# A change to a kernel

A Trainium2 kernel in Tile. Each change is traced through the code before it is run; then its result is given, and at the end why.

## The inputs

From the reference program:

~~~python
D_MODEL = 1024
BATCH = 1
SEQ = 256
DEPTH = 2
CHUNK = 64
LEFT_CHUNKS = 8
BAND = (LEFT_CHUNKS + 1) * CHUNK
HEAD_DIM = 64
N_HEADS_A = 8
N_HEADS_C = 8
WIDTH_A = N_HEADS_A * HEAD_DIM
WIDTH_C = N_HEADS_C * HEAD_DIM
POOL_WINDOWS = (2, 4, 8, 16)
N_POOL_GROUPS = 4
POOL_GROUP_DIM = 128
WIDTH_B = N_POOL_GROUPS * POOL_GROUP_DIM
REL_CLIP = 128
N_REL = 2 * REL_CLIP + 1
N_BRANCHES = 3
D_FF = 2816
Q_BLOCK = 128
N_MOD = 9
EPS = 1e-6
NEG_INF = -1e30
SPLIT_SIZES = (WIDTH_A, WIDTH_A, WIDTH_A, WIDTH_B, WIDTH_C, WIDTH_C, WIDTH_C, N_HEADS_C, N_BRANCHES * D_MODEL)
D_IN = sum(SPLIT_SIZES)
SPLIT_POINTS = tuple(int(p) for p in np.cumsum(SPLIT_SIZES)[:-1])
HEADS_PER_GROUP = 8
DILATION_GROUPS = ((128, 1), (512, 4), (2048, 16))
N_GROUPS = len(DILATION_GROUPS)
N_ATTN_HEADS = N_GROUPS * HEADS_PER_GROUP
QKV_WIDTH = N_ATTN_HEADS * HEAD_DIM
ATTN_OUT = HEADS_PER_GROUP * HEAD_DIM
CONV_WIDTH = D_MODEL
CONV_K = 3
NUM_BUCKETS = 32
MAX_DISTANCE = 2048
BLOCK = 128
def setup_inputs(seed=0):
    out = dict(first_inputs(seed))
    for name, value in second_inputs(seed + 1).items():
        if name != "x":
            out[name + "_2"] = value
    return out
def setup_inputs(seed=0):
    import zlib
    import numpy as np
    out = dict(_drawn_inputs(seed))
    spreads = {}
    factors = {'qk_gain': 7.405, 'pool_scale': 3.37}
    for name, (base, spread) in spreads.items():
        noise = np.random.default_rng([zlib.crc32(name.encode()), seed]).standard_normal(out[name].shape)
        drawn = base * np.exp(spread * noise) if base else spread * noise
        out[name] = __import__('jax').numpy.asarray(drawn.astype(out[name].dtype))
    for name, factor in factors.items():
        out[name] = (out[name] * factor).astype(out[name].dtype)
    return out
~~~

## The kernel

This version passes the check below.

~~~python
from contextlib import ExitStack
import numpy as np
import concourse.bass as bass
import concourse.tile as tile
from concourse import mybir
F32 = mybir.dt.float32
F32R = mybir.dt.float32r
I32 = mybir.dt.int32
AF = mybir.ActivationFunctionType
OP = mybir.AluOpType
AX = mybir.AxisListType
P = 128
D = 1024
KT = D // P
DFF = 2816
W1 = 6664
W2 = 9728
NH = 8
HD = 64
EPS = 1e-6
BIG = 1e30
NEG = -1e30
HL = 10
LAG = 7
RAW = 3
NS = 33
SLOT = 520
MM = 5
TP = 3
GE = 2
GK = 8
class Program:
    def __init__(self, tc, ctx, ins, out):
        self.tc, self.nc, self.i, self.out = tc, tc.nc, ins, out
        pool = lambda name, bufs, **kw: ctx.enter_context(tc.tile_pool(name=name, bufs=bufs, **kw))
        self.const = pool("const", 1)
        self.rawp = pool("raw", RAW)
        self.hlp = pool("hl", HL)
        self.slots = pool("slots", NS)
        self.modp = pool("mods", 1)
        self.adap = pool("ada", 2)
        self.smallp = pool("small", 40)
        self.mmp = pool("mm", MM, space=bass.MemoryType.PSUM)
        self.tpp = pool("tp", TP, space=bass.MemoryType.PSUM)
        self.dram = pool("dram", 1, space=bass.MemoryType.DRAM)
        self.n = 0
        self.units = {}
        self.pos = [0, 0]
        self.mods = {}
        self.zi = 0
        self.guard = None
    def name(self, s):
        self.n += 1
        return f"{s}{self.n}"
    def S(self, shape, dt=F32):
        t = self.slots.tile([P, SLOT], dt, tag="s", name=self.name("s"))
        n = int(np.prod(shape))
        ap = t[:, :n]
        if len(shape) == 2:
            ap = ap.rearrange("p (a b) -> p a b", a=shape[0])
        elif len(shape) == 3:
            ap = ap.rearrange("p (a b c) -> p a b c", a=shape[0], b=shape[1])
        return ap
    def small(self, n, dt=F32):
        t = self.smallp.tile([P, 8], dt, tag="m", name=self.name("m"))
        return t[:, :n]
    def mm(self):
        return self.mmp.tile([P, 512], F32, tag="mm", name=self.name("mm"))
    def tp(self):
        return self.tpp.tile([P, 512], F32, tag="tp", name=self.name("tp"))
    def behind(self, ins):
        if self.guard and self.guard[1] <= self.pos[0] < self.guard[2]:
            self.tc.add_manual_dep(ins.ins, self.guard[0].name, mybir.DependencyInfo(
                mybir.DependencyClass.NoSync, mybir.DependencyReason.DATA), reason="behind")
    def half(self, t, spec, a):
        nc = self.nc
        key = self.pos[t]
        self.pos[t] += 1
        if t == 0:
            w, off, ld, k0, nk, c0, n = spec
            if a == 0:
                raw = self.rawp.tile([P, 4 * SLOT], F32, tag="raw", name=self.name("raw"))
                raw = raw[:, :nk * n].rearrange("p (k n) -> p k n", k=nk)
                src = self.i[w]
                nc.sync.dma_start(raw, bass.AP(tensor=src.tensor, offset=src.offset + off + k0 * P * ld + c0,
                                               ap=[[ld, P], [P * ld, nk], [1, n]]))
                self.raw = raw
            h = nk // 2
            sl = self.raw[:, a * h:(a + 1) * h, :]
            hi = self.hlp.tile([P, 2 * SLOT], F32R, tag="hi", name=self.name("hi"))
            lo = self.hlp.tile([P, 2 * SLOT], F32R, tag="lo", name=self.name("lo"))
            hi = hi[:, :h * n].rearrange("p (k n) -> p k n", k=h)
            lo = lo[:, :h * n].rearrange("p (k n) -> p k n", k=h)
            for r in range(h) if n > 256 else range(0, h, 2):
                rs = [slice(r, r + 1)] if n > 256 else [slice(r, r + 2)]
                if n > SLOT:
                    rs = [(slice(r, r + 1), slice(c, c + 512)) for c in range(0, n, 512)]
                for q in rs:
                    q = (slice(None),) + (q if isinstance(q, tuple) else (q,))
                    nc.scalar.copy(hi[q], sl[q])
                    self.behind(nc.vector.tensor_sub(lo[q], sl[q], hi.bitcast(F32)[q]))
            self.units[key] = (spec, a, hi, lo)
        got = self.units[key]
        assert got[0] == spec and got[1] == a
        if t == 1:
            del self.units[key]
        return got[2], got[3]
    def mm3(self, ps, x, wh, wl, start, stop):
        xh, xl = x
        mm = self.nc.tensor.matmul
        mm(ps, xh, wh, start=start, stop=False)
        mm(ps, xh, wl, start=False, stop=False)
        mm(ps, xl, wh, start=False, stop=stop)
    def gemm(self, t, xT, specs, ps, k0=0, nk=None):
        total = sum(s[4] for s in specs)
        done = 0
        for spec in specs:
            n = spec[6]
            for a in range(2):
                yield
                hi, lo = self.half(t, spec, a)
                for r in range(spec[4] // 2):
                    self.mm3(ps[:, :n], xT[done], hi[:, r, :], lo[:, r, :], done == 0, done == total - 1)
                    done += 1
    def gemm_wide(self, t, xT, w, off, ps2, kts, nk):
        for k in kts:
            spec = (w, off, D, k, 2, 0, D)
            for a in range(2):
                yield
                hi, lo = self.half(t, spec, a)
                for j in range(2):
                    c = slice(j * 512, (j + 1) * 512)
                    self.mm3(ps2[j], xT[k + a], hi[:, 0, c], lo[:, 0, c], k + a == 0, k + a == nk - 1)
    @staticmethod
    def cols(w, off, ld, c0, n, nk=KT):
        if n <= 256:
            return [(w, off, ld, k, 8, c0, n) for k in range(0, nk, 8)]
        return [(w, off, ld, k, 4, c0, n) for k in range(0, nk, 4)]
    def transposes(self, srcs):
        p = self.tp()
        for j, s in enumerate(srcs):
            self.nc.tensor.transpose(p[:, j * P:(j + 1) * P], s, self.ident)
        return p[:, :len(srcs) * P].rearrange("p (a b) -> p a b", b=P)
    def hilo(self, src):
        a = src.shape[1]
        hi = self.S([a, P], F32R)
        lo = self.S([a, P], F32R)
        self.nc.scalar.copy(hi, src)
        self.nc.vector.tensor_sub(lo, src, hi.bitcast(F32))
        return [(hi[:, j, :], lo[:, j, :]) for j in range(a)]
    def hilo_T(self, src):
        m = src.shape[1]
        return self.hilo(self.transposes([src[:, j:j + P] for j in range(0, m, P)]))
    def rsqrt(self, ss, n, inv):
        v = self.nc.vector
        ms, y, mh, a = (self.small(n) for _ in range(4))
        v.tensor_scalar(ms, ss, inv, EPS, op0=OP.mult, op1=OP.add)
        v.tensor_scalar(y.bitcast(I32), ms.bitcast(I32), -0.5, float(0x5F3759DF), op0=OP.mult, op1=OP.add)
        v.tensor_scalar(mh, ms, -0.5, None, op0=OP.mult)
        for _ in range(3):
            if n == 1:
                v.tensor_scalar(a, y, mh, y, op0=OP.mult, op1=OP.mult)
            else:
                v.tensor_mul(a, y, y)
                v.tensor_mul(a, a, mh)
            v.scalar_tensor_tensor(y, a, 1.5, y, op0=OP.add, op1=OP.mult)
        return y
    def rstd_x(self, t):
        nc, x = self.nc, self.x[t]
        scr = self.S([512])
        ss = self.small(2)
        for j in range(2):
            nc.scalar.activation(scr, x[:, j * 512:(j + 1) * 512], AF.Square, accum_out=ss[:, j:j + 1])
        s = self.small(1)
        nc.vector.tensor_add(s, ss[:, 0:1], ss[:, 1:2])
        return self.rsqrt(s, 1, 1.0 / D)
    def norm(self, t, A, B):
        nc, x = self.nc, self.x[t]
        r = self.rstd_x(t)
        out = []
        for j in range(2):
            c = slice(j * 512, (j + 1) * 512)
            h = self.S([512])
            nc.vector.scalar_tensor_tensor(h, x[:, c], r, A[:, c], op0=OP.mult, op1=OP.mult)
            last = nc.vector.tensor_add(h, h, B[:, c])
            out += self.hilo_T(h)
        self.guard = (last.ins, self.pos[0] + GE, self.pos[0] + GE + GK)
        return out
    def residual(self, t, ps2, G):
        nc, x = self.nc, self.x[t]
        for j in range(2):
            c = slice(j * 512, (j + 1) * 512)
            d = self.S([512])
            nc.vector.tensor_mul(d, ps2[j], G[:, c])
            nc.vector.tensor_add(x[:, c], x[:, c], d)
    def ada(self, blk, l, v, j):
        nc = self.nc
        w, b, ca = (("w_ada", "b_ada", self.ca[0]), ("ada_w_2", "ada_b_2", self.ca[1]))[blk]
        w, b = self.i[w], self.i[b]
        ld = 9 * D
        c0 = v * D + j * 512
        z = self.z[self.zi % 2]
        self.zi += 1
        nc.gpsimd.dma_start(z[0:1, :], bass.AP(tensor=b.tensor, offset=b.offset + l * ld + c0, ap=[[ld, 1], [1, 512]]))
        part = self.adap.tile([P, 512], F32, tag="part", name=self.name("part"))
        for u in range(2):
            raw = self.rawp.tile([P, 4 * SLOT], F32, tag="raw", name=self.name("raw"))
            raw = raw[:, :2048].rearrange("p (k n) -> p k n", k=4)
            nc.sync.dma_start(raw, bass.AP(tensor=w.tensor, offset=w.offset + (l * D + u * 512) * ld + c0,
                                           ap=[[ld, P], [P * ld, 4], [1, 512]]))
            for k in range(4):
                kt = u * 4 + k
                self.behind(nc.vector.scalar_tensor_tensor(part, raw[:, k, :], ca[:, kt:kt + 1],
                                                           part if kt else z, op0=OP.mult, op1=OP.add))
        hi = self.S([512], F32R)
        lo = self.S([512], F32R)
        nc.scalar.copy(hi, part)
        nc.vector.tensor_sub(lo, part, hi.bitcast(F32))
        ps = self.tp()
        nc.tensor.matmul(ps, self.ones, hi, start=True, stop=False)
        nc.tensor.matmul(ps, self.ones, lo, start=False, stop=True)
        return ps
    def mod(self, sub, what, j):
        nc = self.nc
        blk, l, s = sub
        if j == 0:
            self.mods[sub, what] = self.modp.tile([P, D], F32, tag=what, name=self.name(what))
        dst = self.mods[sub, what][:, j * 512:(j + 1) * 512]
        ps = self.ada(blk, l, 3 * s + {"B": 0, "A": 1, "G": 2}[what], j)
        if what == "A":
            g = self.i[("norm_gain", "norm_g_2")[blk]]
            gb = self.S([512])
            nc.gpsimd.dma_start(gb, bass.AP(tensor=g.tensor, offset=g.offset + (l * 3 + s) * D + j * 512,
                                            ap=[[0, P], [1, 512]]))
            nc.vector.scalar_tensor_tensor(dst, ps, 1.0, gb, op0=OP.add, op1=OP.mult)
        else:
            nc.scalar.mul(dst, ps, 0.5 if what == "G" else 1.0)
    def ffn(self, t, sub):
        nc = self.nc
        blk, l, s = sub
        f = 0 if s == 0 else 1
        sfx = ("", "_2")[blk]
        m = self.mods
        hT = self.norm(t, m[sub, "A"], m[sub, "B"])
        g = []
        gT = {}
        def prep(i):
            n = min(512, DFF - i * 512)
            gT[i] = self.hilo_T(g[i][:, :n])
        off = (l * 2 + f) * D * DFF
        for j in range(6):
            n = min(512, DFF - j * 512)
            pg = self.mm()
            yield from self.gemm(t, hT, self.cols("ffn_w_gate" + sfx, off, DFF, j * 512, n), pg)
            gj = self.S([512])
            nc.scalar.activation(gj[:, :n], pg[:, :n], AF.Silu)
            pu = self.mm()
            yield from self.gemm(t, hT, self.cols("ffn_w_up" + sfx, off, DFF, j * 512, n), pu)
            nc.vector.tensor_mul(gj[:, :n], gj[:, :n], pu[:, :n])
            g.append(gj)
            if j == 4:
                prep(0)
        del hT
        o = [self.mm(), self.mm()]
        off = (l * 2 + f) * DFF * D
        xT = {}
        for i in range(6):
            for kk, pair in enumerate(gT.pop(i)):
                xT[i * 4 + kk] = pair
            if i + 1 < 6:
                prep(i + 1)
            nk = min(4, 22 - i * 4)
            yield from self.gemm_wide(t, xT, "ffn_w_down" + sfx, off, o, range(i * 4, i * 4 + nk, 2), 22)
        self.residual(t, o, m[sub, "G"])
    def heads_T(self, src, scale):
        p = self.transposes([src[:, j * P:(j + 1) * P] for j in range(4)])
        o = self.S([4, P])
        self.nc.scalar.mul(o, p, scale)
        return o
    def head_norm_T(self, ps, gain):
        nc = self.nc
        sq = self.S([512])
        nc.scalar.activation(sq, ps, AF.Square)
        ss = self.small(NH)
        nc.vector.tensor_reduce(ss, sq.rearrange("p (h e) -> p h e", h=NH), axis=AX.X, op=OP.add)
        r = self.rsqrt(ss, NH, 1.0 / HD)
        n = self.S([512])
        nc.vector.tensor_mul(n.rearrange("p (h e) -> p h e", h=NH), ps.rearrange("p (h e) -> p h e", h=NH),
                             r[:, :, None].to_broadcast([P, NH, HD]))
        return self.heads_T(n, gain)
    def head(self, x, h):
        return x[(h % 2) * HD:(h % 2 + 1) * HD, h // 2, :]
    def weigh(self, t, pv, ssum):
        nc = self.nc
        r = self.small(NH)
        nc.vector.reciprocal(r, ssum)
        o = self.S([512])
        nc.vector.tensor_mul(o.rearrange("p (h e) -> p h e", h=NH), pv.rearrange("p (h e) -> p h e", h=NH),
                             r[:, :, None].to_broadcast([P, NH, HD]))
        return self.hilo_T(o)
    def attend(self, t, qT, kT, V, extra, bias):
        nc = self.nc
        nk = t + 1
        g = 4 // nk
        pv = self.tp()
        ssum = self.small(NH)
        nmin = self.small(NH)
        for h0 in [a + b for a in range(0, NH, 2 * g) for b in range(2)]:
            heads = range(h0, h0 + 2 * g, 2)
            ps = self.tp()[:].rearrange("p (h k c) -> p h k c", h=g, k=nk)
            more = extra(h0, g, ps) if extra else []
            for i, (out, lhs, rhs) in enumerate(more):
                nc.tensor.matmul(out, lhs, rhs, start=i == 0, stop=False, skip_group_check=True)
            for hh, h in enumerate(heads):
                for k in range(nk):
                    nc.tensor.matmul(ps[:, hh, k, :], self.head(qT, h), self.head(kT[k], h),
                                     start=not more, stop=True, skip_group_check=True)
            e = self.S([g, nk * P])
            for hh, h in enumerate(heads):
                nc.vector.tensor_tensor_reduce(e[:, hh, :].rearrange("p (k c) -> p k c", k=nk), ps[:, hh], bias(h),
                                               scale=1.0, scalar=BIG, op0=OP.add, op1=OP.min,
                                               accum_out=nmin[:, h:h + 1])
                nc.scalar.activation(e[:, hh, :], e[:, hh, :], AF.Exp, bias=nmin[:, h:h + 1], scale=-1.0,
                                     accum_out=ssum[:, h:h + 1])
            p = self.transposes([e[:, hh, k * P:(k + 1) * P] for hh in range(g) for k in range(nk)])
            pT = self.S([4, P])
            nc.vector.tensor_copy(pT, p)
            for hh, h in enumerate(heads):
                for k in range(nk):
                    nc.tensor.matmul(pv[:, h * HD:(h + 1) * HD], pT[:, hh * nk + k, :],
                                     V[k][:, h * HD:(h + 1) * HD], start=k == 0, stop=k == nk - 1,
                                     skip_group_check=True)
        return self.weigh(t, pv, ssum)
    def toeplitz(self, tab, row0, rows, off, n, nrow, dst):
        self.nc.gpsimd.dma_start(dst, bass.AP(tensor=tab.tensor, offset=tab.offset + row0 * 384 + off,
                                              ap=[[tab.shape[1] - 1, P], [rows * 384, nrow], [1, n]]))
    def evac(self, ps, n=512):
        o = self.S([n])
        self.nc.scalar.copy(o, ps[:, :n])
        return o
    def gate(self, ps):
        e = self.S([512])
        self.nc.scalar.activation(e, ps, AF.Tanh, scale=0.5)
        return e
    def mixer1(self, t, sub):
        nc = self.nc
        _, l, s = sub
        m, sh = self.mods, self.shared
        off = l * D * W1
        hT = self.norm(t, m[sub, "A"], m[sub, "B"])
        cols = lambda c0, n=512: self.cols("w_in", off, W1, c0, n)
        if t == 0:
            sh.clear()
            qg = self.small(4)
            for a in range(2):
                src = self.i["qk_gain"]
                nc.gpsimd.dma_start(qg[a * HD:(a + 1) * HD, :],
                                    bass.AP(tensor=src.tensor, offset=src.offset + l * HD * 4, ap=[[4, HD], [1, 4]]))
            qs = self.small(4)
            nc.vector.tensor_scalar(qs, qg, -(HD ** -0.5), None, op0=OP.mult)
            fb = self.small(8)
            src = self.i["forget_bias"]
            nc.gpsimd.dma_start(fb, bass.AP(tensor=src.tensor, offset=src.offset + l * NH, ap=[[0, P], [1, NH]]))
            pc = self.small(4)
            nc.gpsimd.dma_start(pc, self.i["pool_scale"][l])
            sh.update(qg=qg, qs=qs, fb=fb, pc=pc)
        qg, qs = sh["qg"], sh["qs"]
        ps = {}
        def proj(name, c0, n=512):
            ps[name] = self.mm()
            yield from self.gemm(t, hT, cols(c0, n), ps[name])
        yield from proj("q", 0)
        qT = self.head_norm_T(ps.pop("q"), qs[:, 0:1])
        yield from proj("k", 512)
        sh["kA", t] = self.head_norm_T(ps.pop("k"), qg[:, 1:2])
        if t == 0:
            for a in range(2):
                for b, o in ((0, 256), (1, 128)):
                    d = self.S([4, P])
                    self.toeplitz(self.tab1[l], 4 * a, 1, o, P, 4, d)
                    sh["bias", b, a] = d
                nc.gpsimd.memset(sh["bias", 0, a][0:HD, :, HD:], BIG)
        yield from proj("v", 1024)
        sh["vA", t] = self.evac(ps.pop("v"))
        if t == 0:
            def bias(h):
                return sh["bias", 0, h // 4][:, h % 4, None, :]
        else:
            both = []
            for h in range(NH):
                both.append(None)
            def bias(h):
                if both[h] is None:
                    b = self.S([2, P])
                    nc.scalar.copy(b[:, 0, :], sh["bias", 1, h // 4][:, h % 4, :])
                    nc.scalar.copy(b[:, 1, :], sh["bias", 0, h // 4][:, h % 4, :])
                    both[h] = b
                return both[h]
        yA = self.attend(t, qT, [sh["kA", k] for k in range(t + 1)], [sh["vA", k] for k in range(t + 1)], None, bias)
        yield from proj("q", 2048)
        qT = self.head_norm_T(ps.pop("q"), qs[:, 2:3])
        yield from proj("k", 2560)
        sh["kC", t] = self.head_norm_T(ps.pop("k"), qg[:, 3:4])
        pv, pf = self.mm(), self.mm()
        done = 0
        for spec in [("w_in", off, W1, k, 4, 3072, 520) for k in (0, 4)]:
            for a in range(2):
                yield
                hi, lo = self.half(t, spec, a)
                for r in range(2):
                    self.mm3(pv, hT[done], hi[:, r, :512], lo[:, r, :512], done == 0, done == 7)
                    self.mm3(pf[:, :8], hT[done], hi[:, r, 512:], lo[:, r, 512:], done == 0, done == 7)
                    done += 1
        sh["vC", t] = self.evac(pv)
        z, n0, n1, ls = (self.small(8) for _ in range(4))
        v = nc.vector
        v.tensor_add(z, pf[:, :8], sh["fb"])
        v.scalar_tensor_tensor(n0, z, -1.0, z, op0=OP.mult, op1=OP.min)
        nc.scalar.activation(n1, n0, AF.Exp)
        nc.scalar.activation(n0, n1, AF.Ln, bias=1.0)
        v.scalar_tensor_tensor(ls, z, 0.0, n0, op0=OP.min, op1=OP.subtract)
        lh, ll = self.small(8, F32R), self.small(8, F32R)
        v.tensor_copy(lh, ls)
        v.tensor_sub(ll, ls, lh.bitcast(F32))
        sh["ls", t] = (lh, ll)
        def spread(part, h0, g, tri):
            o = self.S([g, P], F32R)
            nc.vector.tensor_mul(o, part.bitcast(F32)[:, h0:h0 + 2 * g - 1:2, None].to_broadcast([P, g, P]),
                                 tri.bitcast(F32)[:, None, :].to_broadcast([P, g, P]))
            return o
        def extra(h0, g, pt):
            more = []
            own = [sh["ls", t][part][:, h0:h0 + 2 * g - 1:2, None] for part in range(2)]
            for o in own:
                if t == 0:
                    more.append((pt[:, :, 0, :], self.mtri, o.to_broadcast([P, g, P])))
                else:
                    more.append((pt, self.mtri, o[:, :, None, :].to_broadcast([P, g, 2, P])))
            for part in range(2):
                more.append((pt[:, :, t, :], self.ones, spread(sh["ls", t][part], h0, g, self.tri)))
                if t == 1:
                    more.append((pt[:, :, 0, :], self.ones, spread(sh["ls", 0][part], h0, g, self.ntri)))
            return more
        cm = self.causal[:, None, :] if t == 0 else self.causal2
        yC = self.attend(t, qT, [sh["kC", k] for k in range(t + 1)], [sh["vC", k] for k in range(t + 1)], extra,
                         lambda h: cm)
        yield from proj("u", 1536)
        sh["u", t] = self.evac(ps.pop("u"))
        d = self.tp()[:].rearrange("p (g c) -> p g c", g=4)
        bands = []
        for b in ((0,), (2, 1))[t]:
            bt = self.S([4, P])
            nc.gpsimd.dma_start(bt, self.i["bands"][b])
            bands.append(bt)
        for g in range(4):
            for k in range(t + 1):
                nc.tensor.matmul(d[:, g, :], sh["u", k][:, g * P:(g + 1) * P], bands[k][:, g, :],
                                 start=k == 0, stop=k == t, skip_group_check=True)
        dT = self.S([4, P])
        nc.vector.tensor_copy(dT, d)
        wp = self.S([4, P])
        src = self.i["w_pool"]
        nc.gpsimd.dma_start(wp, bass.AP(tensor=src.tensor, offset=src.offset + l * 4 * P * P,
                                        ap=[[P, P], [P * P, 4], [1, P]]))
        y = self.tp()[:].rearrange("p (g c) -> p g c", g=4)
        for g in range(4):
            nc.tensor.matmul(y[:, g, :], wp[:, g, :], dT[:, g, :], start=True, stop=True, skip_group_check=True)
        yB = self.S([4, P])
        nc.vector.tensor_mul(yB, y, sh["pc"][:, :, None].to_broadcast([P, 4, P]))
        yB = self.hilo(yB)
        mT = []
        for j in range(2):
            for n, yT in enumerate((yA, yB, yC)):
                yield from proj("g", 3592 + n * D + j * 512)
                e = self.gate(ps.pop("g"))
                pb = self.mm()
                yield from self.gemm(t, yT, self.cols("w_branch", (l * 3 + n) * 512 * D, D, j * 512, 512, nk=4), pb)
                if n == 0:
                    acc = e
                nc.vector.scalar_tensor_tensor(e, e, 1.0, pb, op0=OP.add, op1=OP.mult)
                if n:
                    nc.vector.tensor_add(acc, acc, e)
            mT += self.hilo_T(acc)
        o = [self.mm(), self.mm()]
        yield from self.gemm_wide(t, mT, "w_out", l * D * D, o, range(0, KT, 2), KT)
        self.residual(t, o, m[sub, "G"])
    def mixer2(self, t, sub):
        nc = self.nc
        _, l, s = sub
        m, sh = self.mods, self.shared
        off = l * D * W2
        hT = self.norm(t, m[sub, "A"], m[sub, "B"])
        if t == 0:
            sh.clear()
            cw = self.const.tile([P, 3, KT], F32, tag=f"cw{l}", name=f"cw{l}")
            nc.gpsimd.dma_start(cw, self.i["conv_w_2"][l])
            sh["cw"] = cw
        ps = {}
        def proj(name, c0):
            ps[name] = self.mm()
            yield from self.gemm(t, hT, self.cols("w_in_2", off, W2, c0, 512), ps[name])
        qT = []
        for g in range(3):
            yield from proj("q", g * 512)
            qT.append(self.heads_T(self.evac(ps.pop("q")), -(HD ** -0.5)))
        for g in range(3):
            yield from proj("k", 1536 + g * 512)
            sh["k", g, t] = self.heads_T(self.evac(ps.pop("k")), 1.0)
        for g in range(3):
            yield from proj("v", 3072 + g * 512)
            sh["v", g, t] = self.evac(ps.pop("v"))
        nk = t + 1
        kw = nk * P
        pv = self.tp()
        nmin = self.small(NH)
        ssum = self.small(NH)
        parts = ((0, 3),) if t == 0 else ((0, 2), (2, 3))
        for h in range(NH):
            es = []
            for i, (g0, g1) in enumerate(parts):
                b = self.S([g1 - g0, kw])
                self.toeplitz(self.tab2, g0 * NH + h, NH, (256, 128)[t], kw, g1 - g0, b)
                p = self.tp()[:, :(g1 - g0) * kw].rearrange("p (g c) -> p g c", c=kw)
                for g in range(g0, g1):
                    for k in range(nk):
                        nc.tensor.matmul(p[:, g - g0, k * P:(k + 1) * P], self.head(qT[g], h),
                                         self.head(sh["k", g, k], h), start=True, stop=True, skip_group_check=True)
                nc.vector.tensor_tensor_reduce(b, p, b, scale=1.0, scalar=nmin[:, h:h + 1] if i else BIG,
                                               op0=OP.add, op1=OP.min, accum_out=nmin[:, h:h + 1])
                es.append(b)
            sums = self.small(2)
            for i, b in enumerate(es):
                nc.scalar.activation(b, b, AF.Exp, bias=nmin[:, h:h + 1], scale=-1.0,
                                     accum_out=sums[:, i:i + 1] if t else ssum[:, h:h + 1])
            if t:
                nc.vector.tensor_add(ssum[:, h:h + 1], sums[:, 0:1], sums[:, 1:2])
            i = 0
            for (g0, g1), b in zip(parts, es):
                blocks = [(g, k) for g in range(g0, g1) for k in range(nk)]
                pT = self.S([len(blocks), P])
                nc.vector.tensor_copy(pT, self.transposes([b[:, g - g0, k * P:(k + 1) * P] for g, k in blocks]))
                for c, (g, k) in enumerate(blocks):
                    nc.tensor.matmul(pv[:, h * HD:(h + 1) * HD], pT[:, c, :],
                                     sh["v", g, k][:, h * HD:(h + 1) * HD], start=i == 0, stop=i == 3 * nk - 1,
                                     skip_group_check=True)
                    i += 1
        del qT
        yA = self.weigh(t, pv, ssum)
        cw = sh["cw"]
        yC = []
        for j in range(2):
            yield from proj("c", 5632 + j * 512)
            u = self.evac(ps.pop("c"))
            yield from proj("h", 6656 + j * 512)
            nc.vector.tensor_mul(u, u, ps.pop("h"))
            tr = self.transposes([u[:, k * P:(k + 1) * P] for k in range(4)])
            uT = self.S([4, P + 2])
            nc.scalar.copy(uT[:, :, 2:], tr)
            if t == 0:
                nc.vector.memset(uT[:, :, :2], 0.0)
                halo = self.small(8).rearrange("p (a b) -> p a b", a=4)
                nc.vector.tensor_copy(halo, uT[:, :, P:])
                sh["halo", j] = halo
            else:
                nc.vector.tensor_copy(uT[:, :, :2], sh["halo", j])
            y = self.S([4, P])
            for k in range(4):
                kt = j * 4 + k
                nc.scalar.mul(y[:, k, :], uT[:, k, 2:], cw[:, 2, kt:kt + 1])
                for i in (1, 0):
                    nc.vector.scalar_tensor_tensor(y[:, k, :], uT[:, k, i:i + P], cw[:, i, kt:kt + 1], y[:, k, :],
                                                   op0=OP.mult, op1=OP.add)
            yield from proj("b", 4608 + j * 512)
            cb = self.evac(ps.pop("b"))
            nc.vector.tensor_mul(y, y, self.transposes([cb[:, k * P:(k + 1) * P] for k in range(4)]))
            yC += self.hilo(y)
        mT = []
        for j in range(2):
            acc = None
            for c0, yT, w, nkt in ((8704, yA, "w_attn_out_2", 4), (7680, yC, "w_conv_out_2", 8)):
                yield from proj("g", c0 + j * 512)
                e = self.gate(ps.pop("g"))
                pb = self.mm()
                yield from self.gemm(t, yT, self.cols(w, l * nkt * P * D, D, j * 512, 512, nk=nkt), pb)
                nc.vector.scalar_tensor_tensor(e, e, 1.0, pb, op0=OP.add, op1=OP.mult)
                if acc is None:
                    acc = e
                else:
                    nc.vector.tensor_add(acc, acc, e)
            mT += self.hilo_T(acc)
        o = [self.mm(), self.mm()]
        yield from self.gemm_wide(t, mT, "w_o_2", l * D * D, o, range(0, KT, 2), KT)
        self.residual(t, o, m[sub, "G"])
    def last(self, t):
        nc, x = self.nc, self.x[t]
        r = self.rstd_x(t)
        for j in range(2):
            c = slice(j * 512, (j + 1) * 512)
            o = self.S([512])
            nc.vector.scalar_tensor_tensor(o, x[:, c], r, self.fg[:, c], op0=OP.mult, op1=OP.mult)
            nc.scalar.dma_start(self.out[0, t * P:(t + 1) * P, c], o)
    def stream(self, t):
        for sub in self.subs:
            self.at[t] = sub
            self.count[t] = 0
            if sub[2] != 1:
                yield from self.ffn(t, sub)
            elif sub[0] == 0:
                yield from self.mixer1(t, sub)
            else:
                yield from self.mixer2(t, sub)
        self.last(t)
    def consts(self):
        nc, const = self.nc, self.const
        load = lambda ap, src, eng=nc.gpsimd: eng.dma_start(ap, src)
        self.ca = []
        for blk, name in enumerate(("c", "c_2")):
            c = const.tile([P, KT], F32, name=f"c{blk}")
            load(c, self.i[name], nc.sync)
            nc.scalar.activation(c, c, AF.Silu)
            self.ca.append(c)
        self.z = []
        for i in range(2):
            z = const.tile([P, 512], F32, name=f"z{i}")
            nc.vector.memset(z, 0.0)
            self.z.append(z)
        self.ones = const.tile([P, P], F32R, name="ones")
        one = self.S([P])
        nc.vector.memset(one, 1.0)
        nc.vector.tensor_copy(self.ones, one)
        self.ident = const.tile([P, P], F32, name="ident")
        load(self.ident, self.i["ident"], nc.scalar)
    def table(self, rows, n):
        one = self.dram.tile([1, n * 384], F32, name=self.name("row"))
        all_ = self.dram.tile([P, n * 384], F32, name=self.name("table"))
        src = one[:]
        self.nc.gpsimd.dma_start(bass.AP(tensor=src.tensor, offset=src.offset, ap=[[384, n], [1, 384]]), rows)
        self.nc.gpsimd.dma_start(all_[:], bass.AP(tensor=src.tensor, offset=src.offset, ap=[[0, P], [1, n * 384]]))
        return all_[:]
    def late_consts(self):
        nc, const = self.nc, self.const
        load = lambda ap, src: nc.gpsimd.dma_start(ap, src)
        tri = self.S([P])
        load(tri, self.i["tri"])
        self.tri, self.mtri, self.ntri = (const.tile([P, P], F32R, name=n) for n in ("tri", "mtri", "ntri"))
        nc.vector.tensor_copy(self.tri, tri)
        nc.vector.tensor_scalar(self.mtri, tri, -1.0, None, op0=OP.mult)
        nc.vector.tensor_scalar(self.ntri, tri, -1.0, None, op0=OP.add)
        self.causal2 = const.tile([P, 2, P], F32, name="causal2")
        load(self.causal2, self.i["causal"])
        self.causal = self.causal2[:, 1, :]
        self.tab1 = []
        for l in range(2):
            b = self.S([256])
            load(b[:NH], self.i["rel_bias"][l][:, :256])
            e = self.S([384])
            nc.vector.tensor_scalar(e[:NH, :P], b[:NH, 0:1].to_broadcast([NH, P]), -1.0, None, op0=OP.mult)
            nc.vector.tensor_scalar(e[:NH, P:], b[:NH], -1.0, None, op0=OP.mult)
            self.tab1.append(self.table(e[:NH], NH))
        rb = self.S([24])
        load(rb[:32], self.i["rel_bias_2"])
        oh = self.S([384])
        load(oh[:32], self.i["onehot"])
        mk = self.S([384])
        load(mk[:24], self.i["masks"])
        p = self.tp()
        nc.tensor.matmul(p[:24, :384], rb[:32], oh[:32], start=True, stop=True)
        nc.vector.tensor_sub(mk[:24], mk[:24], p[:24, :384])
        self.tab2 = self.table(mk[:24], 24)
    def build(self):
        nc = self.nc
        self.subs = [(b, l, s) for b in range(2) for l in range(2) for s in range(3)]
        self.at, self.count, self.shared = {}, {}, {}
        self.consts()
        first = self.subs[0]
        for what in "AB":
            for j in range(2):
                self.mod(first, what, j)
        self.x = []
        for t in range(2):
            x = self.const.tile([P, D], F32, name=f"x{t}")
            nc.scalar.dma_start(x, self.i["x"][0, t * P:(t + 1) * P, :])
            self.x.append(x)
        gens = [self.stream(0), self.stream(1)]
        jobs = []
        seen = None
        late = False
        step = 0
        alive = True
        while alive:
            if next(gens[0], "end") == "end":
                alive = False
            elif self.at[0] != seen:
                seen = self.at[0]
                start = step
                n = self.subs.index(seen)
                jobs = [(seen, "G", 0), (seen, "G", 1)]
                if n + 1 < len(self.subs):
                    jobs += [(self.subs[n + 1], w, j) for w in "AB" for j in range(2)]
            if step >= LAG:
                next(gens[1])
            if not late and step == 12:
                late = True
                self.late_consts()
            if alive and step - start > LAG + 2 and (step - start - LAG - 3) % 6 == 0 and jobs:
                self.mod(*jobs.pop(0))
            if alive and n + 1 == len(self.subs) and step - start == 50:
                self.fg = self.modp.tile([P, D], F32, tag="A", name="fg")
                g = self.i["final_g_2"]
                nc.gpsimd.dma_start(self.fg, bass.AP(tensor=g.tensor, offset=g.offset, ap=[[0, P], [1, D]]))
            step += 1
        for _ in gens[1]:
            pass
_PLAIN = ["x", "w_ada", "b_ada", "norm_gain", "ffn_w_gate", "ffn_w_up", "ffn_w_down", "w_in", "forget_bias", "w_pool",
          "w_branch", "w_out", "ada_w_2", "ada_b_2", "norm_g_2", "ffn_w_gate_2", "ffn_w_up_2", "ffn_w_down_2",
          "w_in_2", "w_conv_out_2", "w_attn_out_2", "w_o_2", "rel_bias_2", "final_g_2"]
def _constants():
    p = np.arange(P)
    f = np.float32
    out = {"ident": np.eye(P, dtype=f), "tri": (p[:, None] <= p[None, :]).astype(f)}
    causal = np.zeros((P, 2, P), f)
    causal[:, 1] = np.where(p[None, :] > p[:, None], BIG, 0.0)
    out["causal"] = causal
    bands = np.zeros((3, P, 4, P), f)
    for g, w in enumerate((2, 4, 8, 16)):
        s, t = np.arange(2 * P)[:, None], np.arange(2 * P)[None, :]
        count = np.minimum(t + 1, w).astype(f)
        m = np.where((s <= t) & (s > t - w), f(1) / count, f(0)).astype(f) - (s == t).astype(f)
        bands[0, :, g], bands[1, :, g], bands[2, :, g] = m[:P, :P], m[P:, P:], m[:P, P:]
    out["bands"] = bands
    d = 256 - np.arange(384)
    near = np.maximum(d, 0)
    far = np.maximum(near, 1).astype(f)
    large = 16 + (np.log(far / 16) / np.log(2048 / 16) * 16).astype(np.int32)
    bucket = np.where(near < 16, near, np.minimum(large, 31))
    out["onehot"] = (np.arange(32)[:, None] == bucket[None, :]).astype(f)
    ok = np.stack([(d >= 0) & (d <= w) & (d % r == 0) for w, r in ((128, 1), (512, 4), (2048, 16))])
    out["masks"] = np.repeat(np.where(ok, 0.0, BIG).astype(f), 8, axis=0)
    return out
def kernel(**inputs):
    import concourse.bacc as _bacc
    from concourse.bass_utils import run_bass_kernel_spmd as _run
    a = {k: np.ascontiguousarray(inputs[k]) for k in _PLAIN}
    lay = lambda v: np.ascontiguousarray(v)
    for c in ("c", "c_2"):
        a[c] = lay(np.asarray(inputs[c]).reshape(KT, P).T)
    a["qk_gain"] = lay(np.asarray(inputs["qk_gain"]).transpose(0, 2, 1))
    a["pool_scale"] = lay(np.asarray(inputs["pool_scale"]).reshape(2, 4, P).transpose(0, 2, 1))
    a["conv_w_2"] = lay(np.asarray(inputs["conv_w_2"]).reshape(2, 3, KT, P).transpose(0, 3, 1, 2))
    a["rel_bias"] = lay(np.asarray(inputs["rel_bias"])[:, :, ::-1])
    a.update(_constants())
    nc = _bacc.Bacc("TRN2", target_bir_lowering=False, num_devices=1)
    arrays, ins = {}, {}
    for name, v in a.items():
        arrays[f"in_{name}_dram"] = v
        ins[name] = nc.dram_tensor(f"in_{name}_dram", v.shape, mybir.dt.from_np(v.dtype), kind="ExternalInput").ap()
    out = nc.dram_tensor("out_0_dram", (1, 256, D), F32, kind="ExternalOutput").ap()
    with tile.TileContext(nc) as tc, ExitStack() as ctx:
        Program(tc, ctx, ins, out).build()
    r = _run(nc, [arrays], core_ids=[0])
    return r.results[0]["out_0_dram"]
~~~

## The check

Each version is built for the chip and then run in the instruction-level simulator with its race detector on. The run must end, and the outputs must be finite and agree with the reference within bounds. A version can fail by a data race, a semaphore race, a deadlock, NaN or inf, wrong values, a read of memory that it has not written, or a refusal by the build. The simulator fills memory that was never written with NaN and refuses most reads of bytes that still belong to an earlier tile. Tile gives a tile its slot at its first write; tiles of one tag take their slots in the order in which the code first writes them, while other ready work may be reordered; a deadlock over slots is found when the kernel is built.

## Change 1, to the kernel above

~~~diff
--- before.py
+++ after.py
@@ -23,12 +23,15 @@
 HL = 10
 LAG = 7
 RAW = 3
-NS = 33
+NS = 25
 SLOT = 520
-MM = 5
-TP = 3
-GE = 2
-GK = 8
+NA = 8
+MM = 4
+TP = 2
+AT = 2
+PV = 0
+GE = 3
+GK = 4
 class Program:
     def __init__(self, tc, ctx, ins, out):
         self.tc, self.nc, self.i, self.out = tc, tc.nc, ins, out
@@ -37,11 +40,13 @@
         self.rawp = pool("raw", RAW)
         self.hlp = pool("hl", HL)
         self.slots = pool("slots", NS)
+        self.attp = pool("att", NA)
         self.modp = pool("mods", 1)
         self.adap = pool("ada", 2)
         self.smallp = pool("small", 40)
         self.mmp = pool("mm", MM, space=bass.MemoryType.PSUM)
         self.tpp = pool("tp", TP, space=bass.MemoryType.PSUM)
+        self.atp = pool("atp", AT, space=bass.MemoryType.PSUM)
         self.dram = pool("dram", 1, space=bass.MemoryType.DRAM)
         self.n = 0
         self.units = {}
@@ -52,8 +57,8 @@
     def name(self, s):
         self.n += 1
         return f"{s}{self.n}"
-    def S(self, shape, dt=F32):
-        t = self.slots.tile([P, SLOT], dt, tag="s", name=self.name("s"))
+    def S(self, shape, dt=F32, att=False):
+        t = (self.attp if att else self.slots).tile([P, SLOT if not att else 512], dt, tag="a" if att else "s", name=self.name("s"))
         n = int(np.prod(shape))
         ap = t[:, :n]
         if len(shape) == 2:
@@ -66,6 +71,10 @@
         return t[:, :n]
     def mm(self):
         return self.mmp.tile([P, 512], F32, tag="mm", name=self.name("mm"))
+    def at(self):
+        return self.atp.tile([P, 512], F32, tag="at", name=self.name("at"))
+    def pv(self):
+        return (self.mm, self.tp, self.at)[PV]()
     def tp(self):
         return self.tpp.tile([P, 512], F32, tag="tp", name=self.name("tp"))
     def behind(self, ins):
@@ -136,8 +145,8 @@
         if n <= 256:
             return [(w, off, ld, k, 8, c0, n) for k in range(0, nk, 8)]
         return [(w, off, ld, k, 4, c0, n) for k in range(0, nk, 4)]
-    def transposes(self, srcs):
-        p = self.tp()
+    def transposes(self, srcs, att=False):
+        p = self.at() if att else self.tp()
         for j, s in enumerate(srcs):
             self.nc.tensor.transpose(p[:, j * P:(j + 1) * P], s, self.ident)
         return p[:, :len(srcs) * P].rearrange("p (a b) -> p a b", b=P)
@@ -302,12 +311,12 @@
         nc = self.nc
         nk = t + 1
         g = 4 // nk
-        pv = self.tp()
+        pv = self.pv()
         ssum = self.small(NH)
         nmin = self.small(NH)
         for h0 in [a + b for a in range(0, NH, 2 * g) for b in range(2)]:
             heads = range(h0, h0 + 2 * g, 2)
-            ps = self.tp()[:].rearrange("p (h k c) -> p h k c", h=g, k=nk)
+            ps = self.at()[:].rearrange("p (h k c) -> p h k c", h=g, k=nk)
             more = extra(h0, g, ps) if extra else []
             for i, (out, lhs, rhs) in enumerate(more):
                 nc.tensor.matmul(out, lhs, rhs, start=i == 0, stop=False, skip_group_check=True)
@@ -315,15 +324,15 @@
                 for k in range(nk):
                     nc.tensor.matmul(ps[:, hh, k, :], self.head(qT, h), self.head(kT[k], h),
                                      start=not more, stop=True, skip_group_check=True)
-            e = self.S([g, nk * P])
+            e = self.S([g, nk * P], att=True)
             for hh, h in enumerate(heads):
                 nc.vector.tensor_tensor_reduce(e[:, hh, :].rearrange("p (k c) -> p k c", k=nk), ps[:, hh], bias(h),
                                                scale=1.0, scalar=BIG, op0=OP.add, op1=OP.min,
                                                accum_out=nmin[:, h:h + 1])
                 nc.scalar.activation(e[:, hh, :], e[:, hh, :], AF.Exp, bias=nmin[:, h:h + 1], scale=-1.0,
                                      accum_out=ssum[:, h:h + 1])
-            p = self.transposes([e[:, hh, k * P:(k + 1) * P] for hh in range(g) for k in range(nk)])
-            pT = self.S([4, P])
+            p = self.transposes([e[:, hh, k * P:(k + 1) * P] for hh in range(g) for k in range(nk)], att=True)
+            pT = self.S([4, P], att=True)
             nc.vector.tensor_copy(pT, p)
             for hh, h in enumerate(heads):
                 for k in range(nk):
@@ -391,7 +400,7 @@
                 both.append(None)
             def bias(h):
                 if both[h] is None:
-                    b = self.S([2, P])
+                    b = self.S([2, P], att=True)
                     nc.scalar.copy(b[:, 0, :], sh["bias", 1, h // 4][:, h % 4, :])
                     nc.scalar.copy(b[:, 1, :], sh["bias", 0, h // 4][:, h % 4, :])
                     both[h] = b
@@ -424,7 +433,7 @@
         v.tensor_sub(ll, ls, lh.bitcast(F32))
         sh["ls", t] = (lh, ll)
         def spread(part, h0, g, tri):
-            o = self.S([g, P], F32R)
+            o = self.S([g, P], F32R, att=True)
             nc.vector.tensor_mul(o, part.bitcast(F32)[:, h0:h0 + 2 * g - 1:2, None].to_broadcast([P, g, P]),
                                  tri.bitcast(F32)[:, None, :].to_broadcast([P, g, P]))
             return o
@@ -511,16 +520,16 @@
             sh["v", g, t] = self.evac(ps.pop("v"))
         nk = t + 1
         kw = nk * P
-        pv = self.tp()
+        pv = self.pv()
         nmin = self.small(NH)
         ssum = self.small(NH)
         parts = ((0, 3),) if t == 0 else ((0, 2), (2, 3))
         for h in range(NH):
             es = []
             for i, (g0, g1) in enumerate(parts):
-                b = self.S([g1 - g0, kw])
+                b = self.S([g1 - g0, kw], att=True)
                 self.toeplitz(self.tab2, g0 * NH + h, NH, (256, 128)[t], kw, g1 - g0, b)
-                p = self.tp()[:, :(g1 - g0) * kw].rearrange("p (g c) -> p g c", c=kw)
+                p = self.at()[:, :(g1 - g0) * kw].rearrange("p (g c) -> p g c", c=kw)
                 for g in range(g0, g1):
                     for k in range(nk):
                         nc.tensor.matmul(p[:, g - g0, k * P:(k + 1) * P], self.head(qT[g], h),
@@ -537,8 +546,8 @@
             i = 0
             for (g0, g1), b in zip(parts, es):
                 blocks = [(g, k) for g in range(g0, g1) for k in range(nk)]
-                pT = self.S([len(blocks), P])
-                nc.vector.tensor_copy(pT, self.transposes([b[:, g - g0, k * P:(k + 1) * P] for g, k in blocks]))
+                pT = self.S([len(blocks), P], att=True)
+                nc.vector.tensor_copy(pT, self.transposes([b[:, g - g0, k * P:(k + 1) * P] for g, k in blocks], att=True))
                 for c, (g, k) in enumerate(blocks):
                     nc.tensor.matmul(pv[:, h * HD:(h + 1) * HD], pT[:, c, :],
                                      sh["v", g, k][:, h * HD:(h + 1) * HD], start=i == 0, stop=i == 3 * nk - 1,
@@ -601,7 +610,7 @@
             nc.scalar.dma_start(self.out[0, t * P:(t + 1) * P, c], o)
     def stream(self, t):
         for sub in self.subs:
-            self.at[t] = sub
+            self.now[t] = sub
             self.count[t] = 0
             if sub[2] != 1:
                 yield from self.ffn(t, sub)
@@ -670,7 +679,7 @@
     def build(self):
         nc = self.nc
         self.subs = [(b, l, s) for b in range(2) for l in range(2) for s in range(3)]
-        self.at, self.count, self.shared = {}, {}, {}
+        self.now, self.count, self.shared = {}, {}, {}
         self.consts()
         first = self.subs[0]
         for what in "AB":
@@ -690,8 +699,8 @@
         while alive:
             if next(gens[0], "end") == "end":
                 alive = False
-            elif self.at[0] != seen:
-                seen = self.at[0]
+            elif self.now[0] != seen:
+                seen = self.now[0]
                 start = step
                 n = self.subs.index(seen)
                 jobs = [(seen, "G", 0), (seen, "G", 1)]
~~~

### Trace

1. The diff, hunk by hunk.
 - Constants: `NS` 33 to 25, `NA = 8`, `MM` 5 to 4, `TP` 3 to 2, `AT = 2`, `PV = 0`, `GE` 2 to 3, `GK` 8 to 4.
 - Pools: new SBUF pool `att` (tag `a`) and new PSUM pool `atp` (tag `at`).
 - `S` gains `att`, choosing `attp` with a 512-wide tile. New methods `at()` and `pv()`. `transposes` gains `att`.
 - `attend`: `pv` moves to tag `mm`; `ps` and the transposes move to `at`; `e` and `pT` move to `a`.
 - `mixer1`: the `t == 1` bias tiles and `spread` move to `a`.
 - `mixer2`: `pv` to `mm`, `p` and transposes to `at`, `b` and `pT` to `a`.
 - `stream`/`build`: the dict `self.at` becomes `self.now`.

2. Names. A method `at` and a dict `self.at` would collide, but the dict is created as `self.now, self.count, self.shared = {}, {}, {}` and is read as `self.now[0]`. `stream` writes `self.now[t]` before its first yield. `(self.mm, self.tp, self.at)[PV]()` yields `self.mm()`. Closed.

3. Space. Slots were 33·520·4 = 68,640 B per partition; now 25·2,080 + 8·2,048 = 68,384 B, so less. PSUM is 4 + 2 + 2 = 8 banks, the eight banks of 2 KiB that the Trainium skill's PSUM page gives. Largest `att` shapes are `[4,128]`, `[2,256]` and `[3,128]`, all at most 512 elements. Closed.

4. Tag `at`, two slots. In `attend`, `ps` is last read by the reductions before `p` is written, and `p` is read by `tensor_copy(pT, p)` before the next `ps`. `mixer2` is the same: each `p` is consumed into `b` before the next. No yield falls inside either section. One live at a time in program order. Closed.

5. Tag `a`, eight slots. For `mixer1` at `t = 1`, g = 2: four `spread` tiles, then `e`, `pT`; or `e`, two bias tiles, `pT`. Each `both[h]` is used for one head only. `mixer2` at `t = 1`: two `b` and a `pT`. At most about five. Closed.

6. Tag `mm`, four slots. At a yield a stream holds at most two (`o`, or `pv` with `pf`). The new attention `pv` lives only when its own stream holds no other `mm` tile, because `evac` and the add have consumed the projections. Two streams give at most 4. Closed.

7. Tag `tp`, two slots. Each tile (`ada` ps, `d`, `y`, transposes, the `p` of `late_consts`) is consumed before the next and none spans a yield. By count it fits. Its order matters later: tiles of one tag are first written in code order.

8. Tag `s`, 25 slots. The streams have equal unit counts, so stream 1 stays 7 units behind. With relative step r for stream 0, stream 1 is at r − 7 after both advance. `mod` runs after both at r = 10, 16, 22, 28, 34, 40, popping G0, G1, A0, A1, B0, B1. Its `hi` and `lo` from `ada` are two extra `s` tiles, live together.

9. `ffn`: peak in a stream is `hT` 4 + four remaining `g` + `gT` 2 + `gj` = 11. Around r = 43 the other stream has 9, total 20, and 22 with a `mod`. Fits.

10. `mixer1`. At r = 35 stream 0 has `hT` 4, `yA`/`yB`/`yC` 6, `acc` 1 and `u` 1 = 12; stream 1 has `hT` 4, `yA` 2, `yC` 2, `u`, two `bt`, `dT` = 12: 24. At r = 40: 11 + 11 + 2 = 24. At r = 46, during `mT += self.hilo_T(acc)`, 13 + 12 = 25. At r = 51 (13 + 12) and r = 57 (12 + 13) again 25, with no `mod` left in the list. It fits with nothing spare.

11. `mixer2`. Units of stream 0: q 0–11, k 12–23, v 24–35, attention on arriving at 36, `c` 36–39, `h` 40–43. At r = 34: stream 0 has `hT` 4, q 3, k 3, v 2 = 12; stream 1 at 27 has `hT` 4, q 3, k 3 = 10; with `mod` 24. At r = 36: 13 + 11 = 24. Both fit.

12. `mixer2`, r = 40. Stream 0 has run `u = self.evac(ps.pop("c"))` and stops inside `proj("h")`. Its live tiles:
 - `hT`: 4, since `proj` still reads it for h, b and g.
 - `sh["k", g, 0]`: 3, and `sh["v", g, 0]`: 3, which stream 1's attention reads through `sh["k", g, k]` and `sh["v", g, k]`.
 - `yA`: 2, and `u`: 1.
 That is 13. Stream 1 at 33 holds `hT` 4, `qT` 3, `sh["k", g, 1]` 3, and v for g = 0 and 1 (evacuated at 28 and 32): 12. Total 25, every slot taken.

13. At this same step (40 − 10) % 6 = 0 and one job, B1, remains. `ada` does `hi = self.S([512], F32R)` and `nc.scalar.copy(hi, part)`, then `lo`. This needs slots 26 and 27. With the former 33 slots two more fit here.

14. Can later work free a slot while `hi` waits, since ready work may be reordered? Holder by holder:
 - `qT`, k and v of both streams: released only by stream 1's attention, which needs the third v. Its `evac` writes an `s` tile that follows `hi` in tag order. Blocked.
 - `hT` of stream 0: last read by the late g projections, after `uT`, `y` and `cb`, all `s` tiles behind `hi`; the intervening `mm` tiles also need their evacuations. Blocked. `hT` of stream 1 is later still.
 - `yA`: read by `w_attn_out_2`, also after `uT`, `y` and `cb`.
 - `u`: its accessors are `tensor_mul(u, u, ps.pop("h"))` and the transposes. The multiply needs no `s` tile, but the transposes write a `tp` tile. `ada`'s `ps = self.tp()` comes earlier in code, and its first write is the matmul reading `hi`. So the `tp` tile for `u` cannot be first written before `ps`, which waits on `hi`. Blocked.

15. The loop closes: `hi` waits for a slot; the earliest holder to go, `u`, waits for a transpose into `tp`; that `tp` tile stands behind `ps`; `ps` waits for `hi`. All other holders wait on `s` tiles behind `hi`. No schedule that keeps tag order avoids it.

16. Remaining places. `GE`/`GK` alter only which weight units get a `behind` edge, from an already emitted `last` to later vector subtractions or multiplies; `last` depends only on earlier work, so order stays forward. The reduced pools add no unordered access, since Tile makes the waits. The matmul start flags around `pv` are unaltered by the move to another bank.

17. Weighing. Names, shapes, space, `mm`, `at` and `a` close. The shrink of `slots` to 25 fits `ffn` and, exactly, `mixer1`, but the sixth modulation job in `mixer2` finds 25 live tiles and needs two more. The expected failure is a slot deadlock found while building, before any value is computed.

Verdict before the run: it deadlocks (chance of passing: 7 in 100).

### Result

The version deadlocked.

~~~text
DeadlockException: Deadlock detected!
Tile s2995_15105 (needed by I-15107, InstTensorCopy from kernel.py::226) is waiting for a slot of tag 's' of pool 'slots' (bufs=25); all of that tag's slots are held by s2721_13834, s2722_13835, s2725_13846, s2726_13847, s2764_14043, s2765_14044, s2768_14055, s2769_14056, s2794_14176, s2812_14272, s2818_14294, s2836_14390, s2842_14412, s2862_14511, s2868_14533, s2880_14607, s2884_14622, s2903_14720, s2907_14735, s2924_14825, s2928_14840, s2975_14998, s2976_14999, s2986_15067, s2990_15082.
Tile mm3104_15581 (needed by I-15607, InstMatmult from kernel.py::120) is waiting for a slot of tag 'mm' of pool 'mm' (bufs=4); all of that tag's slots are held by mm2987_15069, mm3007_15173, mm3087_15477, mm3094_15514.
Tile hi3118_15653 (needed by I-15655, InstTensorCopy from kernel.py::109) is waiting for a slot of tag 'hi' of pool 'hl' (bufs=10); all of that tag's slots are held by hi2999_15115, hi3001_15133, hi3004_15153, hi3088_15478, hi3096_15523, hi3098_15541, hi3101_15561, hi3105_15582, hi3113_15615, hi3115_15633.
Tile s3048_15328 (needed by I-15329, InstDMACopy from kernel.py::344) is waiting for a slot of tag 'a' of pool 'att' (bufs=8); all of that tag's slots are held by s3017_15205, s3024_15230, s3026_15241, s3033_15266, s3035_15277, s3042_15302, s3044_15313, s3046_15320.
Tile raw3148_15829 (needed by I-15830, InstDMACopy from kernel.py::94) is waiting for a slot of tag 'raw' of pool 'raw' (bufs=3); all of that tag's slots are held by raw3117_15651, raw3128_15715, raw3133_15753.
If the tiles on a line above must be live at the same time, raise bufs= for their tag or give some of them another tag.
  line 767, in kernel: with tile.TileContext(nc) as tc, ExitStack() as ctx:
~~~

## Trying a fix

Steps 12 to 15 found this fault. The first line's `s2995_15105` is step 13's B1 `hi`. Its tag `s` lists 25 holders, `s2990_15082` being step 12's `u`. With `lo` the demand is 27 against `NS = 25`. The repair tried here supplies 27 slots without exceeding proven space.

~~~diff
--- before.py
+++ after.py
@@ -24,7 +24,7 @@
 LAG = 7
 RAW = 3
-NS = 25
+NS = 27
 SLOT = 520
-NA = 8
+NA = 6
 MM = 4
 TP = 2
~~~

`hi` and `lo` get slots 26 and 27; stream 1's third v later makes 13 + 13 = 26, without a `mod`. The gate phase peaks near 25. Tag `a` needs four, the `spread` tiles, under `NA = 6`. Space is 27·2,080 + 6·2,048 = 68,448 B, below the original 68,640 B. The remaining risks are a miscounted transition and a fault in the simulated run that the deadlock hid; both look small. Chance of passing: 87 in 100.

The patched version passed the check.

The patched version passed, so 27 slots of `s` and six of `a` suffice with `pv` still on tag `mm`; it was not run on a chip. The patch cures the fault and keeps the split of pools. It gives up two `att` slots of run-ahead. Moving the B1 job in `build` to a step with fewer live tiles would not by itself do, since the forecast's 26 still exceeds 25. Neither changed line was run alone.

## Why change 1 failed

The rule that decides the case is that tiles of one tag are first written in code order, which the stated check gives. So a tile that waits for a slot also holds back every later tile of its tag. That `u` is kept by the order of `tp` is likely, since the message names no `tp` tile. Before the change, `NS = 33` protected these lines.

On a chip. The build stops while the instructions are being ordered, so no program exists and nothing reaches a chip.

The trace in hindsight. The verdict before the run was right. Steps 12 to 15 decided it, and they hold. The recount also agrees for step 3 (52,000 + 16,384 = 68,384 bytes), step 8 (six jobs, steps 10 to 40) and step 11 (24 and 24). The trace stopped at the first shortage; three steps later stream 1's third `v` makes 26 with no job in play, so `NS = 25` was short there too. The patched version keeps `MM = 4`, `TP = 2`, `AT = 2`, `PV = 0`, `GE = 3` and `GK = 4`, so its pass bears out step 6's count with `pv` on `mm`. Step 5's "about five" was loose, but six slots passed. Step 10 overcounts at two places: at r = 46 `acc` has been read by the transposes before `hi` and `lo` are written, which makes 12 + 12 = 24, and at r = 35 the matmuls have read `u` and the two `bt` before `dT` is written. Its 25 at r = 51 and r = 57 stands, so `mixer1` still had nothing spare. No run named a second fault.

To carry over. When a shared tag's slot count is cut in a kernel of interleaved streams, count the live tiles of both streams at every step, with those where a side job also draws from that tag, and check whether any holder can leave without a later tile of that tag or a later tile of another ordered tag.
